# A change to a kernel

A Trainium2 kernel in raw Bass. Each change is traced through the code before it is run; then its result is given, and at the end why.

## The inputs

From the reference program:

~~~python
D_MODEL = 2048
BATCH = 1
SEQ = 256
DEPTH = 1
ATTN_WIDTH = D_MODEL // 2
ATTN_HEAD_DIM = 128
N_ATTN_HEADS = ATTN_WIDTH // ATTN_HEAD_DIM
SSM_WIDTH = D_MODEL - ATTN_WIDTH
SSM_HEAD_DIM = 64
N_SSM_HEADS = SSM_WIDTH // SSM_HEAD_DIM
N_SSM_GROUPS = 2
SSM_HEADS_PER_GROUP = N_SSM_HEADS // N_SSM_GROUPS
D_STATE = 128
SSM_CONV = 4
SSM_CHUNK = 256
SSM_CONV_CH = SSM_WIDTH + 2 * N_SSM_GROUPS * D_STATE
MOBA_BLOCK = 256
MOBA_TOPK = 3
MOBA_Q_CHUNK = 32
REL_BUCKETS = 32
REL_MAX_DIST = 128
FFN_DIM = 5632
FFN_CONV = 3
IN_COLS = 3 * ATTN_WIDTH + 2 * SSM_WIDTH + 2 * N_SSM_GROUPS * D_STATE + N_SSM_HEADS
EPS = 1e-6
GRID_W = 64
MEM_LEN = 256
NA_HEADS = 8
NA_HEAD_DIM = 128
NA_WIDTH = NA_HEADS * NA_HEAD_DIM
NA_ROWS_MAX = 8
NA_COLS = 16
MLA_HEADS = 8
MLA_Q_RANK = 512
MLA_KV_RANK = 256
MLA_NOPE_DIM = 128
MLA_ROPE_DIM = 64
MLA_V_DIM = 128
MLA_QK_DIM = MLA_NOPE_DIM + MLA_ROPE_DIM
MLA_WIDTH = MLA_HEADS * MLA_V_DIM
ROPE_THETA = 10000.0
Q_BLOCK = 128
X_HEADS = 4
def setup_inputs(seed=0):
    out = dict(first_inputs(seed))
    for name, value in second_inputs(seed + 1).items():
        if name != "x":
            out[name + "_2"] = value
    return out
def setup_inputs(seed=0):
    import zlib
    import numpy as np
    out = dict(_drawn_inputs(seed))
    spreads = {}
    factors = {'norm_mix_g': 2.761,
     'conv_ssm_b': 8.0,
     'd_skip': 4.111,
     'ssm_norm_g': 3.47,
     'norm_ffn_g': 3.278,
     'conv_ffn_b': 8.0,
     'ln_mix_2': 2.926,
     'q_norm_2': 8.0,
     'kv_norm_2': 4.916,
     'na_out_norm_2': 5.122,
     'mla_out_norm_2': 5.479,
     'ln_mem_2': 8.0,
     'mem_norm_2': 8.0,
     'ln_ffn_2': 5.037,
     'final_norm_2': 2.789}
    for name, (base, spread) in spreads.items():
        noise = np.random.default_rng([zlib.crc32(name.encode()), seed]).standard_normal(out[name].shape)
        drawn = base * np.exp(spread * noise) if base else spread * noise
        out[name] = __import__('jax').numpy.asarray(drawn.astype(out[name].dtype))
    for name, factor in factors.items():
        out[name] = (out[name] * factor).astype(out[name].dtype)
    return out
~~~

## The kernel

This version passes the check below. Parts that the changes do not touch are left out, as marked.

~~~python
from contextlib import ExitStack
import numpy as np
import concourse.bass as bass
from concourse import mybir
F32 = mybir.dt.float32
F32R = mybir.dt.float32r
I32 = mybir.dt.int32
ALU = mybir.AluOpType
ACT = mybir.ActivationFunctionType
AX_X = mybir.AxisListType.X
P = 128
D = 2048
S = 256
# ... lines 14 to 25 left out
REL = 512
GRID = 64
STREAM = [("xk", 16), ("xv", 16), ("xs", 8), ("dt", 1), ("bz", 12), ("qkv", 24), ("wb", 8), ("wa", 8), ("up", 88), ("down", 44),
# ... lines 29 to 35 left out
H0 = {k: 2 * v for k, v in T0.items()}
GROUPS = [("msum", 1), ("xk", 4), ("xv", 4), ("xs", 2), ("dt", 1), ("bz", 3), ("qkv", 6), ("wb", 4), ("wa", 4), ("up", 22), ("down", 2),
          ("wc", 2), ("wq", 2), ("krot", 1), ("wk", 8), ("uq", 3), ("rot", 1), ("ukv", 4), ("wa2", 6),
          ("wb2", 6), ("xq", 7), ("xo", 7), ("gu", 22), ("down2", 2)]
G0, _g = {}, 0
for _name, _n in GROUPS:
    G0[_name] = _g
# ... lines 43 to 60 left out
VEC = [("c", 16), ("b_ada", 96), ("mix_g", 16), ("attn_g", 8), ("ssm_g", 8), ("cs_w", 48),
       ("cs_b", 12), ("dskip", 8), ("ffn_g", 16), ("cf_b", 88), ("cf_w", 264),
# ... lines 63 to 116 left out
def block_program(nc, stream, ada, xT, memT, vecs, consts, onehot, relb, rpb_dram, fin_row, out, rel_small,
                  rel_dram, k_dram, v_dram):
    ctx = ExitStack()
    with ctx:
        def sb(name, shape, dt=F32):
            return ctx.enter_context(nc.sbuf_tensor(name, shape, dt))
        def sem(name):
            return ctx.enter_context(nc.semaphore(name))
# ... lines 125 to 157 left out
        bias = work[:, 0:1024].rearrange("p (r n) -> p r n", r=2)
# ... lines 159 to 161 left out
        conv = work[:, 0:2048].rearrange("p (r c t) -> p r c t", r=2, t=S)
# ... lines 163 to 165 left out
        ps = ctx.enter_context(nc.psum_tensor("ps", [P, 8, 512], F32))
# ... lines 167 to 172 left out
        row_a, row_b, row_c = rstd[:, 0:S], rstd[:, S:2 * S], rstd[:, 2 * S:3 * S]
        def part(k):
            return stage_v[:, k * S:(k + 1) * S]
        def part2(k):
            return scratch[:, k * S:(k + 1) * S]
        fin_ln = small[:, 48:64]
        fin_sq, fin_v, fin_u, fin_y = small[:, 48:56], small[:, 56:58], small[:, 58:60], small[:, 60:62]
        def res_tok(q):
            return res[:, 4 * q:4 * q + 4, :].rearrange("p (t c) n -> p t (c n)", t=2)
        def turned_quad(q):
            return ps[:, 4 + 2 * (q % 2):6 + 2 * (q % 2), :]
        def tok(i, t):
            return small[:, 40 + 4 * i + t:41 + 4 * i + t]
        def over_chunks(row, n):
            return row.unsqueeze(1).broadcast_to([P, n, S])
        def sq2(k, n=4):
            return sq[:, k % 2, 0:n * S].rearrange("p (c t) -> p c t", t=S)
        def tmp_of(k):
            return tmp[:, k % 2, :].rearrange("p (c t) -> p c t", t=S)
        def head_gain(h):
            return col("na_g", h) if h < 8 else col("mla_g", h - 8)
        def x_out():
            return ps[:, 6:8, :].rearrange("p b (c t) -> p (b c) t", t=S)
        def ffn_pair(p):
            return work[:, 2048 + p % 4 * 512:2560 + p % 4 * 512].rearrange("p (c t) -> p c t", t=S)
        def early(k):
            return arena[:, 10240 + k * S:10240 + (k + 1) * S]
        def ada_part(p):
            return ps[:, 4 + 2 * p:6 + 2 * p, :].rearrange("p b n -> p (b n)")
        def stage(g):
            return arena[:, g * 1024:(g + 1) * 1024]
        s_const, s_vec, first_landed = sem("s_const"), sem("s_vec"), sem("first_landed")
        s_res = [sem(f"s_res{q}") for q in range(4)]
        s_mem = [sem(f"s_mem{q}") for q in range(4)]
        raw_landed = [sem(f"raw_landed{i}") for i in range(RAW)]
        ada_landed = [sem(f"ada_landed{i}") for i in range(4)]
        hi_ready, lo_ready = sem("hi_ready"), sem("lo_ready")
        half_used = sem("half_used")
        evac = [sem("evac0"), sem("evac1")]
        evac_b = sem("evac_b")
        ones_ready = sem("ones_ready")
        ada_used, ada_summed, mod_ready = sem("ada_used"), sem("ada_summed"), sem("mod_ready")
        dve_step = sem("dve_step")
# ... lines 216 to 222 stand in the diff
        spill = [sem(f"spill{g}") for g in range(8)]
        reload_done, y_scaled = sem("reload_done"), sem("y_scaled")
        s_ready, max_ready, exp_done, p_ready = (sem("s_ready"), sem("max_ready"),
                                                 sem("exp_done"), sem("p_ready"))
        pt_ready, pt_copied, o_ready, o_evac = (sem("pt_ready"), sem("pt_copied"),
                                                sem("o_ready"), sem("o_evac"))
        c_ready = sem("c_ready")
        dt_exp, dt_done = sem("dt_exp"), sem("dt_done")
        dt_copied, dt_turned = sem("dt_copied"), sem("dt_turned")
        xt_ready, xt_copied, gram_ready, gram_masked = (sem("xt_ready"), sem("xt_copied"),
                                                        sem("gram_ready"), sem("gram_masked"))
        seg_ready, seg_summed, decay_ready, m_ready, y_ready, y_done = (
            sem("seg_ready"), sem("seg_summed"), sem("decay_ready"), sem("m_ready"),
            sem("y_ready"), sem("y_done"))
        rot_ready, rot_done = sem("rot_ready"), sem("rot_done")
        out_ready, out_scaled, out_own, s_out = sem("out_ready"), sem("out_scaled"), sem("out_own"), sem("s_out")
        s_gain, rt_ready, rt_copied = sem("s_gain"), sem("rt_ready"), sem("rt_copied")
        tok_done, last_y, fsq_ready, fin_ready = sem("tok_done"), sem("last_y"), sem("fsq_ready"), sem("fin_ready")
        sq2_ready, sq2_done = sem("sq2_ready"), sem("sq2_done")
        r_ready, r_summed, row_ready = sem("r_ready"), sem("r_summed"), sem("row_ready")
        tok_ps, tok_ready = sem("tok_ps"), sem("tok_ready")
        last_res, last_sq = sem("last_res"), sem("last_sq")
        wa_pair, log_ready, root_ready = sem("wa_pair"), sem("log_ready"), sem("root_ready")
        fs_ready, fh_ready, fl_ready = sem("fs_ready"), sem("fh_ready"), sem("fl_ready")
        xr_ready, mod_scaled = sem("xr_ready"), sem("mod_scaled")
        lc_ready, two_added = sem("lc_ready"), sem("two_added")
        fg_ready, hsq_ready, gs_ready = sem("fg_ready"), sem("hsq_ready"), sem("gs_ready")
        def col(name, i=0, n=1):
            return vec[:, V0[name] + i:V0[name] + i + n]
        def const(name, a=0, b=None):
            width = dict(CONST)[name]
            return con[:, C0[name] + a:C0[name] + (width if b is None else b)]
        def acc(G):
            return ps[:, 2 * (G % 2):2 * (G % 2) + 2, :].rearrange("p b (c t) -> p (b c) t", t=S)
        def acc_pair(G):
            return ps[:, 2 * (G % 2):2 * (G % 2) + 2, :].rearrange("p f (a t) -> p f a t", a=2)
        def acc_two(g):
            return ps[:, 4 * (g % 2):4 * (g % 2) + 4, :].rearrange("p c (a t) -> p c a t", t=S)
        def low_sums(g):
            return work[:, 2048 + g % 2 * 1024:3072 + g % 2 * 1024].rearrange("p (c t) -> p c t", t=S)
        def acc_tok(G):
            return ps[:, 2 * (G % 2):2 * (G % 2) + 2, :]
# ... lines 265 to 269 left out
        def head_out(u, chunks):
            if chunks == 1:
                return ps[:, 6 + u % 2:7 + u % 2, 0:S]
            return acc(u)[:, 0:chunks, :]
# ... lines 274 to 283 left out
        def _(sp):
            def stream_tile(t, first=False, i=None, step=4):
                if not first:
                    sp.wait_ge(lo_ready, 2 * t - 2 * RAW + 2 if i is None else i * 2 * step + (2 * t - 2 * RAW + 2))
                sp.dma_start(raw[:, t % RAW], stream[t if i is None else i * step + t])\
                  .then_inc(raw_landed[t % RAW], 16)
            def ada_row(n):
                if ADA_LAST[n] is not None:
# ... lines 292 to 371 left out
        def _(pool):
            pool.memset(ones[:, :], 1.0).then_inc(ones_ready, 1)
            def low_part(h, i=None):
                pool.wait_ge(hi_ready, h + 1 if i is None else i * 8 + (h + 1))
# ... lines 376 to 383 left out
        def _(act):
            def hi(h, base):
                n = base if h is None else h + base
                tile_slot = (base // 2) % 4
                count = 16 * (base // 8 + 1)
                if h is None and base == 0:
                    act.wait_ge(first_landed, 16)
                else:
                    act.wait_ge(raw_landed[tile_slot], count if h is None else h * 2 + count)
                if h is not None or base >= SLOTS:
                    act.wait_ge(half_used, n - SLOTS + 1)
                act.copy(w_hi[:, base % 4],
                         raw[:, tile_slot, (base % 2) * HALF:(base % 2 + 1) * HALF]).then_inc(hi_ready, 1)
            def his(base, n, h=None):
                for i in range(n):
                    hi(h, base + i)
            def group_done(halves):
                act.wait_ge(half_used, halves)
            def gained(dst, src, gain, n=4):
                for j in range(n):
                    ins = act.activation(dst[:, j, :], src[:, j, :], ACT.Copy, scale=gain(j))
                return ins
            def square2(k, src, n=4):
                if k >= 2:
                    act.wait_ge(sq2_done, k - 1)
                act.activation(sq2(k, n), src, ACT.Square).then_inc(sq2_ready, 1)
            def res_quad(q):
                return res[:, 4 * q:4 * q + 4, :]
            def operand(name, q, at, free):
                k = tmp_before(name) + q
                act.wait_ge(tmp_ready, k + 1)
                act.wait_ge(half_used, free)
                act.copy(a_hi[:, at:at + 4, :], tmp_of(k)).then_inc(ah_ready, 1)
            def load_bias(u, kind, h):
                slot = bias[:, u % 2, :]
                if kind == "moba":
                    for qt in range(2):
                        src = bass.AP(rel_dram.tensor, h * P * REL + S - 1 - P * qt, [[REL - 1, P], [1, seen(u, qt)]])
                        act.dma_start(slot[:, keys(u, qt)], src).then_inc(bias_landed[u % 2], 16)
                else:
                    act.dma_start(slot, rpb_dram[h]).then_inc(bias_landed[u % 2], 16)
            def exp_head(u):
                act.wait_ge(max_ready, u + 1)
                src = logit[:, u % 2, :] if u < 16 else ps[:, 4 + u % 2, :]
                for qt in range(2):
                    ins = act.activation(prob[:, u % 2, keys(u, qt)], src[:, keys(u, qt)],
                                         ACT.Exp, bias=small[:, 4 * (u % 2) + qt:4 * (u % 2) + qt + 1],
                                         scale=1.0 if u < 16 else 192 ** -0.5,
# ... lines 432 to 441 left out
            def head_operand(u, queries, at, gain, free):
# ... lines 443 to 445 left out
                act.wait_ge(half_used, free)
                act.activation(a_hi[:, at, :], o, ACT.Copy, scale=gain).then_inc(ah_ready, 1)
# ... lines 448 to 451 left out
            act.activation(small[:, 16:32], col("c", 0, 16), ACT.Silu).then_inc(c_ready, 1)
            memory = region(0, 16)
            his(0, 1)
            for q in range(4):
# ... lines 456 to 458 left out
                gained(tmp_of(q), memory[:, 4 * q:4 * q + 4, :], lambda j: col("mem_g", 4 * q + j)).then_inc(tmp_ready, 1)
# ... lines 460 to 468 left out
            def mix_operand(q):
# ... lines 470 to 472 left out
                for j in range(4):
                    c = 4 * q + j
                    ins = act.activation(t[:, j, :], t[:, j, :], ACT.Identity, bias=mod[:, 1, c:c + 1],
                                         scale=mod[:, 0, c:c + 1])
                ins.then_inc(tmp_ready, 1)
                operand("mix", q, 4 * q, 58 + 2 * q)
            for h in range(2, 64):
                hi(None, h + 3)
                if h == 3:
                    square2(2, memory[:, 8:12, :])
                if h == 4:
                    square2(3, memory[:, 12:16, :])
                if h == 6:
                    act.wait_ge(rel_row, 1)
                    act.dma_start(rel_small, tab_row).then_inc(scr_stored, 16)
                if h in (29, 31, 33, 35):
                    q = (29, 31, 33, 35).index(h)
                    act.wait_ge(s_res[q], 16)
                    square2(K0["mix"] + q, res_quad(q))
                if h in (44, 50, 57):
                    g = (44, 50, 57).index(h)
                    group_done(40 + 8 * g)
                    G = G0["xv"] + g
                    if g == 0:
                        act.wait_ge(tok_ready, 1)
                    st = stage(4 + g).rearrange("p (t n) -> p t n", t=2)
                    for t in range(2):
                        ins = act.activation(st[:, t, :], acc_tok(G)[:, t, :], ACT.Copy, scale=tok(0, t))
                    ins.then_inc(evac[G % 2], 1)
                    if g == 2:
                        spill_out(6)
                if h == 61:
                    act.wait_ge(mod_ready, 2)
                    act.wait_ge(mod_scaled, 1)
                    mix_operand(0)
                if h == 62:
                    mix_operand(1)
            group_done(64)
            G = G0["xv"] + 3
            st = stage(7).rearrange("p (t n) -> p t n", t=2)
            for t in range(2):
                ins = act.activation(st[:, t, :], acc_tok(G)[:, t, :], ACT.Copy, scale=tok(0, t))
            ins.then_inc(evac[G % 2], 1)
            mix_operand(2)
            his(67, 1)
            mix_operand(3)
            spill_out(7)
            for g in range(2):
                spill_out(g)
            hx, hb, hq = H0["xs"], H0["bz"], H0["qkv"]
            def rel_rows(j):
# ... lines 524 to 530 stand in the diff
            his(hx + 12, 1)
# ... lines 532 to 542 stand in the diff
            act.activation(dts[:, 3, 0:16], col("alog", 0, 16), ACT.Exp).then_inc(dt_exp, 1)
            his(hb + 16, 3)
            for j in range(2):
                group_done(hb + 16 + 8 * j)
                G = G0["bz"] + 1 + j
                if j == 0:
                    act.wait_ge(ada_used, ADA_Z)
                act.activation(z_r[:, 4 * j:4 * j + 4, :], acc(G), ACT.Silu).then_inc(evac[G % 2], 1)
                if j == 0:
                    his(hb + 19, 8)
            for g in (0, 1, 4, 5):
                act.wait_ge(spill[g], 16)
            def qkv_out(g):
                G = G0["qkv"] + g
                group_done(hq + 8 * g + 8)
                if g == 2:
                    act.wait_ge(spill[2], 16)
                    act.wait_ge(spill[3], 16)
                if g == 0:
                    act.wait_ge(ada_used, ADA_Q)
                if g < 4:
                    act.copy(region(0, 16)[:, 4 * g:4 * g + 4, :], acc(G)).then_inc(evac[G % 2], 1)
                else:
                    j = g - 4
                    act.copy(v_r[:, :, 512 * j:512 * j + 512], acc_tok(G)).then_inc(evac[G % 2], 1)
            def mixs_high(q):
                act.wait_ge(y_scaled, q + 1)
                act.wait_ge(half_used, hq + 46 + 2 * q)
                act.copy(a_hi[:, 8 + 4 * q:12 + 4 * q, :], z_r[:, 4 * q:4 * q + 4, :]).then_inc(ah_ready, 1)
            def beside(a, b):
                for h in range(a, b):
                    hi(None, h + 3)
                    if h in (hq + 5, hq + 7):
                        spill_out(2 + (h - hq - 5) // 2)
                    if h == hq + 9:
                        act.wait_ge(scr_stored, 16)
                    if h in (hq + 9, hq + 11, hq + 13, hq + 15):
                        rel_rows((h - hq - 9) // 2)
                    if h + 1 == H0["wb"]:
                        mixs_high(1)
                    if h + 2 == H0["wb"]:
                        mixs_high(0)
                    if h < H0["wb"] and (h + 1 - hq) % 8 == 0:
                        qkv_out((h - hq) // 8)
            def segment_in(h):
# ... lines 588 to 590 left out
                act.activation(r[:, 0:S], tri, ACT.Copy, scale=dts[:, 11, h:h + 1])
                act.activation(r[:, S:S + P], tri[:, 0:P], ACT.Copy, scale=dts[:, 11, 16 + h:17 + h])\
# ... lines 593 to 617 left out
            def moba_operand(u):
                head_operand(u, q_r[:, u, :], u, col("attn_g", u), hq + 41 + u // 2)
# ... lines 620 to 655 left out
            act.activation(row_b, ps[:, 4, 0:S], ACT.Ln, scale=1.0 / D, bias=small[:, 36:37]).then_inc(log_ready, 1)
            act.wait_ge(log_ready, 1)
            act.activation(row_a, row_b, ACT.Exp, scale=-0.5).then_inc(root_ready, 1)
            for c in range(16):
                act.wait_ge(fs_ready, c + 1)
                if c == 0:
                    act.wait_ge(half_used, hu)
                act.activation(a_hi[:, c, :], ffn_pair(c // 2)[:, c % 2, :], ACT.Identity, bias=mod[:, 4, c:c + 1])\
                   .then_inc(fh_ready, 1)
            his(hu + 4, 4)
            def ffn_silu(par, G, i=None):
                act.wait_ge(evac[G % 2], G // 2 + 1 if i is None else i + (G // 2 + 1))
                act.activation(conv[:, par, 0:2, :], conv[:, par, 0:2, :], ACT.Silu).then_inc(silu_ready, 1)
            def hidden_high(name, n):
# ... lines 670 to 675 left out
                act.wait_ge(half_used, H0[name] + (2 * n - 6 if n < 2 else 4 * (n - 1) + late))
# ... lines 677 to 691 left out
            def second_sums(name, g, i=None):
                halves = H0[name] + 8 * g + 8
                act.wait_ge(half_used, halves if i is None else i * 16 + halves)
                taken = g - 1 if name == "up" else 22 + g - 3
                if taken > 0:
                    act.wait_ge(two_added, taken if i is None else i * 2 + taken)
# ... lines 698 to 722 left out
            def fin_squares(q):
                square2(K0["lnmix"] + 2 * q, res_quad(q))
                act.wait_ge(sq2_ready, K0["lnmix"] + 2 * q + 1)
                gained(res_quad(q), res_quad(q), lambda j: col("fin_g", 4 * q + j)).then_inc(fg_ready, 1)
# ... lines 727 to 750 left out
            gained(ckv_r[:, 0:4, :], ckv_r[:, 0:4, :], lambda j: col("q_g", j)).then_inc(tmp_ready, 1)
# ... lines 752 to 755 left out
            gained(ckv_r[:, 4:6, :], ckv_r[:, 4:6, :], lambda j: col("kv_g", j), 2).then_inc(tmp_ready, 1)
# ... lines 757 to 765 left out
            def side(i):
                if i == 2:
                    act.wait_ge(tmp_ready, t_qkv + 1)
                    act.wait_ge(half_used, hw2 + 58)
                    act.copy(a_hi[:, 8:12, :], ckv_r[:, 0:4, :]).then_inc(ah_ready, 1)
                if i == 3:
                    act.wait_ge(tmp_ready, t_qkv + 2)
                    act.wait_ge(half_used, hw2 + 59)
                    act.copy(a_hi[:, 12:14, :], ckv_r[:, 4:6, :]).then_inc(ah_ready, 1)
                if i in (14, 15):
# ... lines 776 to 780 left out
                    for t in range(2):
                        ins = act.activation(v2_r[:, t, 512 * j:512 * j + 512], acc_tok(G)[:, t, :], ACT.Copy,
                                             scale=tok(1, t))
# ... lines 784 to 800 left out
            hb2, hx = H0["wb2"], H0["xq"]
# ... lines 802 to 809 left out
            def operand_of(name, q, from_, free, gain):
                residual_ready(from_)(q)
                with_gain(name, q, lambda j: col(gain, 4 * q + j))
# ... lines 813 to 820 left out
            for q in range(2, 4):
                operand_of("lnmem", q, "wb2", hx, "lnmem_g")
            his(hx + 4, 2)
            square2(K0["lnmem"] + 2, res_quad(2))
            his(hx + 6, 1)
            square2(K0["lnmem"] + 3, res_quad(3))
            his(hx + 7, 4)
            def exp_x(u):
                act.wait_ge(max_ready, u + 1)
                for qt in range(2):
                    ins = act.activation(prob[:, u % 2, qt * S:(qt + 1) * S], ps[:, 4, qt * S:(qt + 1) * S],
                                         ACT.Exp, bias=small[:, 4 * (u % 2) + qt:4 * (u % 2) + qt + 1],
                                         scale=512 ** -0.5,
# ... lines 834 to 838 left out
            def xo_high(q, src):
                act.wait_ge(half_used, hx + 29 + q)
                act.copy(a_hi[:, 4 * q:4 * q + 4, :], src).then_inc(ah_ready, 1)
            for x in range(4):
                h0 = hx + 8 * x + 8
# ... lines 844 to 860 left out
                else:
                    act.wait_ge(half_used, hx + 32)
# ... lines 863 to 867 left out
            def ffn_gain(q):
                residual_ready("xo")(q)
                with_gain("lnffn", q, lambda j: col("lnffn_g", 4 * q + j))
# ... lines 871 to 889 left out
            def gate_silu(par, g, i=None):
                act.wait_ge(gs_ready, g + 1 if i is None else i * 2 + (g + 1))
                act.activation(conv[:, par, 0:2, :], conv[:, par, 0:2, :], ACT.Silu).then_inc(silu_ready, 1)
# ... lines 893 to 906 left out
            def gate_two(g, i=None):
                h = None if i is None else i * 16
# ... lines 909 to 934 left out
            def fin2_scaled(t):
                act.wait_ge(fin_ready, t + 1)
                for q in range(2):
                    y = res_tok(q)[:, t, :]
                    act.activation(y, y, ACT.Copy, scale=fin_y[:, t:t + 1]).then_inc(out_scaled if q == 0 else out_own, 1)
# ... lines 940 to 952 left out
        def _(pe):
            def wait_half(h, i=None, step=0):
                pe.wait_ge(lo_ready, h + 1 if i is None else i * step + (h + 1))
            def wait_high(h, i=None, step=0):
                pe.wait_ge(hi_ready, h + 1 if i is None else i * step + (h + 1))
            def half_T(h, out4, c0, first, last, chunks=4, i=None, step=0):
# ... lines 959 to 961 left out
                for k in range(2):
                    for f in range(chunks):
                        o, w = out4[:, f, :], cols(k, f)
                        pe.matmul(o, w_hi[:, h % SLOTS, w], a_hi[:, c0 + k, :], start=first and k == 0 and f % 2 == 0,
# ... lines 966 to 973 left out
                mm.then_inc(half_used, 1)
            def half_chunks(h, g, c0, first, last, chunks_ready):
# ... lines 976 to 978 left out
                for k in range(2):
                    pe.wait_ge(fh_ready, chunks_ready + k)
                    for f in range(4):
                        pe.matmul(acc_two(g)[:, f, 0, :], w_hi[:, h % SLOTS, cols(k, f)], a_hi[:, c0 + k, :],
                                  start=first and k == 0, stop=False, skip_group_check=True)
# ... lines 984 to 992 left out
                mm.then_inc(half_used, 1)
            def half_two(h, g, c0, first, last, i=None, step=0, turned=0):
# ... lines 995 to 997 left out
                for k in range(2):
                    for f in range(4):
                        pe.matmul(acc_two(g + turned)[:, f], w_hi[:, h % SLOTS, cols(k, f)], a_both[:, c0 + k],
                                  start=first and k == 0, stop=False, skip_group_check=True)
# ... lines 1002 to 1006 left out
                mm.then_inc(half_used, 1)
            def half_pair(h, G, c0, first, last):
# ... lines 1009 to 1011 left out
                for k in range(4):
                    for f in range(2):
                        pe.matmul(acc_pair(G)[:, f], w_hi[:, h % SLOTS, cols(k, f)], a_both[:, c0 + k],
                                  start=first and k == 0, stop=False, skip_group_check=True)
# ... lines 1016 to 1020 left out
                mm.then_inc(half_used, 1)
# ... lines 1022 to 1027 left out
            def group_two(name, g, i=None):
                G, h0 = G0[name] + g, H0[name] + 8 * g
                n = G // 2
                pe.wait_ge(evac[G % 2], n if i is None else i + n)
                for s in range(8):
                    half_two(h0 + s, g, 2 * s, s == 0, s == 7, i, 16, int(name == "gu"))
            def half_N(h, out2, c0, first, last, i=None, step=0):
                wait_high(h, i, step)
                for k in range(2):
                    for t in range(2):
                        w, a = slice(k * 512, k * 512 + 512), slice(t * P, (t + 1) * P)
                        pe.matmul(out2[:, t, :], a_hi[:, c0 + k, a], w_hi[:, h % SLOTS, w],
                                  start=first and k == 0, stop=False, skip_group_check=True)
# ... lines 1041 to 1048 left out
                mm.then_inc(half_used, 1)
            def al_quad(k):
                pe.wait_ge(al_ready, k)
            def group(kind, G, h0, al=None, i=None, chunks=4):
                n = G // 2
                pe.wait_ge(evac[G % 2], n if i is None else i + n) if (i is not None or n) else None
                for s in range(8):
                    if al is not None and s % 2 == 0:
                        al_quad(al + s // 2 + 1)
                    if kind == "T":
                        half_T(h0 + s, acc(G), 2 * s, s == 0, s == 7, chunks, i, 16)
                    else:
                        half_N(h0 + s, acc_tok(G), 2 * s, s == 0, s == 7, i, 16)
            def groups(kind, name, a, b, al=None):
                G, h = G0[name], H0[name]
                if al is not None:
# ... lines 1065 to 1074 left out
            def half_of(kind, name, n, per=8, c0=0, al=None):
# ... lines 1076 to 1079 left out
                if al is not None and s % 2 == 0:
                    al_quad(al + s // 2 + 1)
                if kind == "T":
                    half_T(h, acc(G), c0 + 2 * s, s == 0, s == per - 1)
# ... lines 1084 to 1101 left out
            def transposed(src, o):
                for t in range(2):
                    mm = pe.transpose(o[:, t * P:(t + 1) * P], src[:, t * P:(t + 1) * P], ident)
# ... lines 1105 to 1130 left out
            groups("T", "xs", 0, 2, al=al_before("mix"))
# ... lines 1132 to 1142 left out
            mm.then_inc(half_used, 2)
# ... lines 1144 to 1149 left out
            for n in range(24):
# ... lines 1151 to 1154 left out
                half_of("T", "bz", n)
# ... lines 1156 to 1164 left out
            pe.wait_ge(silu_ready, 2)
# ... lines 1166 to 1174 left out
            pe.wait_ge(silu_ready, 3)
# ... lines 1176 to 1302 left out
            for p in range(2):
                for s in range(4):
# ... lines 1305 to 1307 left out
                    for k in range(2):
                        for f in range(2 * p, 2 * p + 2):
                            w = slice(k * 512 + f * P, k * 512 + (f + 1) * P)
                            o, c = acc(G)[:, f, :], 2 * s + k
# ... lines 1312 to 1317 left out
                    if p == 1:
                        mm.then_inc(half_used, 1)
# ... lines 1320 to 1351 left out
            def down(name, hs0):
# ... lines 1353 to 1355 left out
                def step(half, n, i, first, last):
                    par = n % 2
                    base_n = base + 4 * n
                    pe.wait_ge(hl_ready, hs0 + n + 1 if i is None else i * 2 + (hs0 + n + 1))
                    for s in range(4):
                        cg, kp = s // 2, s % 2
                        if first and kp == 0 and half == 0:
                            c = cg if name == "down" else 0
                            pe.wait_ge(evac[sets[c]], (G + c) // 2)
                        if first and kp == 0 and half == 1 and name == "down2":
                            pe.wait_ge(evac[sets[1]], (G + 1) // 2)
                        if first and s == 0 and half == 0 and name == "down":
                            pe.wait_ge(mod_ready, len(ADA_ORDER))
                        if first and kp == 0 and half == 1 and name == "down":
                            pe.wait_ge(evac[sets[cg]], (G + cg) // 2 + 1)
                        if name == "down":
                            half_two(base_n + s, cg, par * 4 + 2 * kp, first and kp == 0, last and kp == 1, i, 8)
                        else:
                            half_N(base_n + s, outs_tok[half][cg], par * 4 + 2 * kp, first and kp == 0,
# ... lines 1375 to 1423 left out
            def win2_half(n):
# ... lines 1425 to 1438 left out
                if g < 6:
                    half_T(h, acc(G), c0, s == 0, s == 7, 3 if g == 1 else 4)
                else:
                    half_N(h, acc_tok(G), c0, s == 0, s == 7)
            def rotate(name, G, chunks):
                pe.wait_ge(evac[G % 2], G // 2)
                for j, c in enumerate(chunks):
                    mm = pe.matmul(acc(G)[:, j, :], const("rot"), ckv_r[:, c, :], start=True, stop=True,
# ... lines 1447 to 1471 left out
            def side(i):
                for h in BESIDE2[i]:
# ... lines 1474 to 1479 left out
                    elif h < H0["ukv"]:
# ... lines 1481 to 1486 left out
                        half_T(h, acc(G), 8 + 2 * s, s == 0, s == 1)
                    elif h < H0["wa2"]:
# ... lines 1489 to 1493 left out
                        if n < 2:
                            half_T(h, acc(G), 12, True, True)
# ... lines 1496 to 1501 left out
            def mix_half(name, heads, n, c0):
# ... lines 1503 to 1511 left out
                half_T(h, acc(G), c0 + 2 * s, s == 0, s == 3)
# ... lines 1513 to 1632 left out
        def _(dve):
            linked = [0]
            def link(ins):
                linked[0] += 1
                ins.then_inc(dve_step, 1)
            def settle(extra=None):
                dve.wait_ge(dve_step, linked[0] if extra is None else extra + linked[0])
# ... lines 1640 to 1675 left out
            def ada_mod(s, bank=7, at=0):
                dve.wait_ge(ada_summed, s + 1)
                sl = ADA_ORDER[s]
                dve.tensor_tensor(mod[:, s, :], ps[:, bank, at:at + 16], col("b_ada", 16 * sl, 16), ALU.add)\
                   .then_inc(mod_ready, 1)
                dve.wait_ge(mod_ready, s + 1)
                if sl in (1, 4):
                    g = col("mix_g" if sl == 1 else "ffn_g", 0, 16)
# ... lines 1684 to 1706 left out
            def add_up(k, dst, n=4):
                dve.wait_ge(sq2_ready, k + 1)
                dve.tensor_reduce(dst, sq2(k, n).rearrange("p c t -> p t c"), AX_X, ALU.add).then_inc(sq2_done, 1)
# ... lines 1710 to 1712 left out
            def low(name, q, at, src):
                dve.wait_ge(ah_ready, al_before(name) + q + 1)
                dve.tensor_tensor(a_lo[:, at:at + 4, :], src, a_hi[:, at:at + 4, :].bitcast(F32),
# ... lines 1716 to 1725 left out
            def out_rows(dst, G, row, halves, n=4):
                dve.wait_ge(half_used, halves)
                dve.tensor_tensor(dst, acc(G)[:, 0:n, :], over_chunks(row, n), ALU.mult).then_inc(evac[G % 2], 1)
            def pair_rows(dst, G, row, halves):
                dve.wait_ge(half_used, halves)
                hi, lo = acc_pair(G)[:, :, 0, :], acc_pair(G)[:, :, 1, :]
                link(dve.tensor_tensor(dst, hi, over_chunks(row, 2), ALU.mult))
                link(dve.tensor_tensor(lo, lo, over_chunks(row, 2), ALU.mult))
                settle()
                dve.tensor_tensor(dst, lo, dst, ALU.add).then_inc(evac[G % 2], 1)
            def pair_residual(q, s, G, halves, row=None):
                dve.wait_ge(half_used, halves)
                hi, lo = acc_pair(G)[:, :, 0, :], acc_pair(G)[:, :, 1, :]
                r = res[:, 4 * q + 2 * s:4 * q + 2 * s + 2, :]
                if row is not None:
# ... lines 1741 to 1753 left out
            def front(u):
                dve.wait_ge(s_ready, u + 1)
                src = ps[:, 4 + u % 2, :]
                neg = small[:, 4 * (u % 2):4 * (u % 2) + 2]
                lo = keys(u, 0).start
                if u < 16:
                    b = bias[:, u % 2, :]
# ... lines 1761 to 1764 left out
                    link(dve.scalar_tensor_tensor(out=logit[:, u % 2, lo:512], in0=src[:, lo:512], scalar=HD ** -0.5,
                                                  in1=b[:, lo:512], op0=ALU.mult, op1=ALU.add))
                    settle()
                    src = logit[:, u % 2, :]
                if lo:
                    for qt in range(2):
                        ins = dve.tensor_reduce(neg[:, qt:qt + 1], src[:, keys(u, qt)], AX_X, ALU.max, negate=True)
                else:
                    ins = dve.tensor_reduce(neg, src.rearrange("p (q k) -> p q k", q=2), AX_X, ALU.max, negate=True)
# ... lines 1774 to 1776 left out
                    ins = dve.tensor_scalar(neg, neg, 192 ** -0.5, None, ALU.mult)
                ins.then_inc(max_ready, 1)
            def back(u):
                dve.wait_ge(exp_done, u + 1)
                r = small[:, 32 + 2 * (u % 2):34 + 2 * (u % 2)]
                link(dve.reciprocal(r, small[:, 8 + 4 * (u % 2):10 + 4 * (u % 2)]))
                settle()
                for qt in range(2):
                    o = prob[:, u % 2, keys(u, qt)]
                    ins = dve.tensor_scalar(o, o, r[:, qt:qt + 1], None, ALU.mult)
                ins.then_inc(p_ready, 1)
            def head_low(u, at, gain, n):
                dve.wait_ge(ah_ready, n)
                dve.scalar_tensor_tensor(out=a_lo[:, at, :], in0=ps[:, 6 + u % 2, 0:S], scalar=gain,
                                         in1=a_hi[:, at, :].bitcast(F32), op0=ALU.mult, op1=ALU.subtract)\
                   .then_inc(al_ready, 1)
            def heads_sum(n, src, dst):
                dve.wait_ge(hsq_ready, n)
                dve.tensor_reduce(dst, src.rearrange("p c t -> p t c"), AX_X, ALU.add).then_inc(r_ready, 1)
            def residual(q, src, halves, signal, gate=None):
                dve.wait_ge(half_used, halves)
                r = res[:, 4 * q:4 * q + 4, :]
                if gate is None:
                    ins = dve.tensor_tensor(r, src, r, ALU.add)
                else:
                    for j in range(4):
                        ins = dve.scalar_tensor_tensor(out=r[:, j, :], in0=src[:, j, :],
                                                       scalar=mod[:, gate, 4 * q + j:4 * q + j + 1],
                                                       in1=r[:, j, :], op0=ALU.mult, op1=ALU.add)
                ins.then_inc(signal, 1)
            def hidden_low(hs0, n):
                dve.wait_ge(hs_ready, hs0 + n + 1)
                quad, a = n % 11, (n % 2) * 4
                dve.tensor_tensor(a_lo[:, a:a + 4, :], hidden[:, 4 * quad:4 * quad + 4, :],
                                  a_hi[:, a:a + 4, :].bitcast(F32), ALU.subtract).then_inc(hl_ready, 1)
            def down(name, hs0, residual_of, between):
                for n in range(2, 22):
                    if n == 12:
                        for c in range(2):
                            G = G0[name] + c
                            residual_of(c, H0[name] + 42 + 2 * c, evac[G % 2])
                    hidden_low(hs0, n)
                    between(n)
# ... lines 1820 to 1832 stand in the diff
                        if shift < taps - 1:
                            link(ins)
                ins.then_inc(signal, 1)
# ... lines 1836 to 1845 stand in the diff
            dve.memset(small[:, 36:37], EPS)
            dve.wait_ge(s_vec, 16)
            dve.tensor_tensor(fin_ln, col("fin_g", 0, 16), col("lnmix_g", 0, 16), ALU.mult)
            dve.wait_ge(c_ready, 1)
            for q in range(4):
                low_of_ring("mem", q, 4 * q)
            add_up(0, early(0))
            add_up(1, early(1))
            ada_rows(2)
            dve.wait_ge(rel_ps, 1)
            settle()
            dve.tensor_copy(tab_row[:, 0:S], ps[0:8, 1, 0:S]).then_inc(rel_row, 1)
            add_up(2, early(2))
            add_up(3, early(3))
            parts_ready(3)
            ada_rows(4)
            v, u = ps[:, 7, 0:S], ps[:, 7, S:2 * S]
            means("mem", (v, D))
            root(v, u, row_c)
            dve.engine_nop().then_inc(row_ready, 1)
            def boundary(s):
                ada_mod(s)
                if s == 0:
                    tok_copy(0, 1)
            for h in range(7, 64):
                if h % 8 == 0 and h <= 32:
                    g = h // 8 - 1
                    G = G0["xk"] + g
                    st = stage(g).rearrange("p (c t) -> p c t", t=S)
                    out_rows(st, G, row_c, h)
                if h in (30, 32, 34, 36):
                    q = (h - 30) // 2
                    add_up(K0["mix"] + q, early(q))
                    if q == 3:
                        parts_ready(7)
                if h == 40:
                    boundary(0)
                if h == 43:
                    means("mix", (ps[:, 6, 0:S], D))
                    root(ps[:, 6, 0:S], ps[:, 6, S:2 * S], row_a)
                if h == 62:
                    boundary(1)
                ada_rows(rows_by(h))
# ... lines 1889 to 1898 left out
            hx, hb, hq, hw, ha = H0["xs"], H0["bz"], H0["qkv"], H0["wb"], H0["wa"]
# ... lines 1900 to 1902 left out
            rows_to(hx + 5)
            conv_ssm("xs", 0, 0, 0)
            rows_to(hx + 11)
            conv_ssm("xs", 1, 1, 1)
            G = G0["dt"]
            dve.wait_ge(half_used, H0["dt"] + 2)
            dve.tensor_copy(dt_row, acc_tok(G)[0:16, 0, 0:S]).then_inc(dt_copied, 1)
            rows_to(hb + 3)
            dve.wait_ge(dt_turned, 1)
            for t in range(2):
                ins = dve.tensor_tensor(dts[:, 0, 16 * t:16 * t + 16], acc_tok(G)[:, 1, 16 * t:16 * t + 16],
                                        col("dtb", 0, 16), ALU.add)
# ... lines 1915 to 1918 left out
            rows_to(hb + 5)
            conv_ssm("bz", 0, 2, 0)
            rows_to(hb + 15)
# ... lines 1922 to 1955 left out
            rows_to(hb + 23)
# ... lines 1957 to 1972 left out
            def gate_y(c):
                dve.wait_ge(y_ready, 2 * c + 2)
                o = head_state(c)
                link(dve.scalar_tensor_tensor(out=o, in0=xs_r[:, c, :], scalar=col("dskip", c), in1=o,
# ... lines 1977 to 1997 left out
            for c in range(8):
                g = c // 4
                ins = dve.scalar_tensor_tensor(out=z_r[:, c, :], in0=z_r[:, c, :], scalar=col("ssm_g", c),
# ... lines 2001 to 2003 left out
            def moba_low(u):
                head_low(u, u, col("attn_g", u), moba_at(u) + 1)
            def mixs_low(q):
                low("mixs", q, 8 + 4 * q, z_r[:, 4 * q:4 * q + 4, :])
            def residual_part(name, q, gate):
                G = G0[name] + q
                residual(q, acc(G), H0[name] + 4 * q + 4, evac[G % 2], gate)
# ... lines 2011 to 2040 left out
            def wa_out(q, a, b):
# ... lines 2042 to 2044 left out
                else:
                    dve.wait_ge(half_used, ha + 4 * q + 4)
                for j in range(a, b):
                    o = acc(G)[:, j, :]
# ... lines 2049 to 2052 left out
                return dve.tensor_tensor(res_quad(q)[:, a:b, :], acc(G)[:, a:b, :], res_quad(q)[:, a:b, :], ALU.add)
# ... lines 2054 to 2098 left out
            def both_sums(g, n, i=None, turned=0):
                dve.wait_ge(lc_ready, n + 1 if i is None else i * 2 + (n + 1))
                o = acc_two(g + turned)[:, :, 0, :]
                dve.tensor_tensor(o, o, low_sums(g), ALU.add).then_inc(two_added, 1)
                dve.wait_ge(two_added, n + 1 if i is None else i * 2 + (n + 1))
            def up_conv(g, i=None, extra=None):
                G = G0["up"] + g
                both_sums(g, g, i)
                if g >= 2:
                    dve.wait_ge(hid_ready, g - 1 if i is None else i * 2 + (g - 1))
                def column(name, n, k):
                    if i is None:
                        return col(name, n)
                    return vec[:, bass.ds(i * k + (V0[name] + n), 1)]
                convolve(conv[:, g % 2], acc_two(g)[:, :, 0, :], lambda c, t: column("cf_w", 12 * g + 3 * c + t, 24),
                         lambda c: column("cf_b", 4 * g + c, 8), 3, evac[G % 2], extra)
            def up_gate(g, i=None):
                base = 3 + g + 1
                dve.wait_ge(silu_ready, base if i is None else i * 2 + base)
                o = hidden[:, 2 * g:2 * g + 2, :] if i is None else hidden[:, bass.ds(i * 4 + 2 * g, 2), :]
                dve.tensor_tensor(o, conv[:, g % 2, 0:2, :], conv[:, g % 2, 2:4, :], ALU.mult)\
# ... lines 2120 to 2136 left out
            def up_turn(g0, i=None):
                for g in range(g0, g0 + 2):
                    up_conv(g, i, None if i is None else i * PER_TURN)
# ... lines 2140 to 2158 left out
            def residual_row(q, src, halves, signal, count, row):
                dve.wait_ge(half_used, halves)
                t = scratch.rearrange("p (c t) -> p c t", t=S)
                link(dve.tensor_tensor(t, src, over_chunks(row, 4), ALU.mult))
                settle()
                dve.tensor_tensor(res_quad(q), res_quad(q), t, ALU.add).then_inc(signal, 1)
                dve.wait_ge(signal, count)
# ... lines 2166 to 2174 left out
            def gated_out(q, halves, signal):
                dve.wait_ge(half_used, halves)
# ... lines 2177 to 2186 left out
                ins.then_inc(signal, 1)
# ... lines 2188 to 2216 left out
            def win2_out(dst, g):
                for s in range(2):
                    pair_rows(dst[:, 2 * s:2 * s + 2, :], win2_pair(g, s), row_a, hw2 + 8 * g + 4 * s + 4)
            win2_out(q_r[:, 0:4, :], 2)
            def rotated(n, G, chunks):
                sc = scratch[:, 0:chunks * S].rearrange("p (c t) -> p c t", t=S)
                dve.wait_ge(rot_ready, n)
                dve.tensor_tensor(sc, acc(G)[:, 0:chunks, :], over_chunks(const("sin"), chunks), ALU.mult)\
# ... lines 2225 to 2236 left out
            def turned_in_banks(n, G, chunks):
# ... lines 2238 to 2241 left out
                o = acc(G)[:, 0:chunks, :]
# ... lines 2243 to 2256 left out
            def out_tok(dst, G, i, halves):
                dve.wait_ge(half_used, halves)
                for t in range(2):
                    ins = dve.tensor_scalar(dst[:, t, :], acc_tok(G)[:, t, :], tok(i, t), None, ALU.mult)
                ins.then_inc(evac[G % 2], 1)
            out_tok(v_r[:, :, 0:512], win2_group(6), 0, hw2 + 56)
            hq2, hk2, ha2, hb2, hx = H0["uq"], H0["ukv"], H0["wa2"], H0["wb2"], H0["xq"]
            def mix_out(name, g, row):
                G = G0[name] + g
                residual_row(g, acc(G), H0[name] + 4 * g + 4, evac[G % 2], G // 2 + 1, row)
# ... lines 2267 to 2339 left out
            def xo_low(q, src):
                low("xo", q, 4 * q, src)
            def xq_pair(x, s):
                pair_rows(qx_r[:, 4 * x + 2 * s:4 * x + 2 * s + 2, :], pair_group("xq", x, s), row_c,
                          hx + 8 * x + 4 * s + 4)
            for x in range(4):
                u = 24 + x
                if x == 0:
                    out_rows(qx_r[:, 0:4, :], G0["xq"], row_c, hx + 8)
# ... lines 2349 to 2371 left out
            residual(0, acc(G), ho + 8, evac[G % 2])
# ... lines 2373 to 2391 left out
            def gu_sums(g):
                return acc(G0["gu"] + g) if g < 2 else acc_two(g + 1)[:, :, 0, :]
            def gate_rows(g, i=None):
                if g < 2:
                    dve.wait_ge(half_used, hg + 8 * g + 8)
                else:
                    both_sums(g, 22 + g - 2, i, 1)
                dve.tensor_tensor(conv[:, g % 2, 0:2, :], gu_sums(g)[:, 0:2, :], over_chunks(row_a, 2), ALU.mult)\
                   .then_inc(gs_ready, 1)
            def swiglu(g, i=None):
                G, base = G0["gu"] + g, 25 + g + 1
                dve.wait_ge(silu_ready, base if i is None else i * 2 + base)
                o = hidden[:, 2 * g:2 * g + 2, :] if i is None else hidden[:, bass.ds(i * 4 + 2 * g, 2), :]
                dve.tensor_tensor(o, gu_sums(g)[:, 2:4, :], conv[:, g % 2, 0:2, :], ALU.mult)\
# ... lines 2406 to 2420 left out
            def token_out(q, halves, signal):
                dve.wait_ge(half_used, halves)
                for t in range(2):
                    ins = token_residual(q, t, ps[:, 4 + 2 * q:6 + 2 * q, :])
                ins.then_inc(signal, 1)
# ... lines 2426 to 2482 left out
def _in_pairs(w, first=0, last=None):
    w = [w[:, 512 * g:512 * g + 512] for g in range(w.shape[1] // 512)]
    last = len(w) if last is None else last
    return np.concatenate([_tiles(c, 256, 8) if first <= g < last else _tiles(c) for g, c in enumerate(w)])
# ... lines 2487 to 2491 left out
    both = np.stack([gate.reshape(k, -1, 256), value.reshape(k, -1, 256)], axis=2)
# ... lines 2493 to 2498 left out
    after = (p[:, None] > p[None, :]).astype(np.float32)
# ... lines 2500 to 2526 left out
def _layout(a):
# ... lines 2528 to 2554 left out
    parts = {"c": _cols(a["c"][0]), "b_ada": _cols(a["b_ada"][0]), "mix_g": _cols(a["norm_mix_g"][0]),
             "attn_g": _cols(a["attn_norm_g"][0]), "ssm_g": _cols(a["ssm_norm_g"][0]), "cs_w": csw,
             "cs_b": _cols(a["conv_ssm_b"][0]), "dskip": _cols(np.repeat(a["d_skip"][0], 64)),
# ... lines 2558 to 2586 left out
~~~

## The check

Each version is built for the chip and then run in the instruction-level simulator with its race detector on. The run must end, and the outputs must be finite and agree with the reference within bounds. A version can fail by a data race, a semaphore race, a deadlock, NaN or inf, wrong values, a read of memory that it has not written, or a refusal by the build. The simulator fills memory that was never written with NaN and refuses most reads of bytes that still belong to an earlier tile. The race detector takes semaphore waits and drains, with what follows from them, as order. Queue order serves between TensorE's matmuls and transposes, except in the row-tile case below; on another engine it does not order a compute instruction's write after an earlier compute instruction's read, whatever the distance. It also counts as data races, when nothing orders them, two engines on one PSUM bank and 32-partition quadrant, reads included; two matmuls from different row tiles of one tiling mode into one bank and quadrant; and two Pool instructions in which different Q7 cores both read or both write the same 16 partitions, the cores being counted from each operand's start partition. A wait on an engine's compute instruction covers its earlier compute instructions. Most reads of SBUF or PSUM bytes last written under another tensor's name are refused, padding included.

## Change 1, to the kernel above

~~~diff
--- before.py
+++ after.py
@@ -216,7 +216,7 @@
         fold_ready, dts_ready, zsq_ready = sem("fold_ready"), sem("dts_ready"), sem("zsq_ready")
         tmp_ready, ah_ready, al_ready = sem("tmp_ready"), sem("ah_ready"), sem("al_ready")
         hid_ready, hs_ready, hl_ready = sem("hid_ready"), sem("hs_ready"), sem("hl_ready")
-        silu_ready = sem("silu_ready")
+        silu_ready, tap_ready = sem("silu_ready"), sem("tap_ready")
         scr_stored, rel_landed = sem("scr_stored"), sem("rel_landed")
         rel_ps, rel_row = sem("rel_ps"), sem("rel_row")
         bias_landed = [sem("bias_landed0"), sem("bias_landed1")]
@@ -524,7 +524,15 @@
                 dst = bass.AP(rel_dram.tensor, 2 * j * P * REL, [[REL, P], [P * REL, 2], [1, REL]])
                 src = bass.AP(rel_small.tensor, 2 * j * REL, [[0, P], [REL, 2], [1, REL]])
                 act.dma_start(dst, src).then_inc(scr_stored, 16)
-            his(hx + 4, 8)
+            def first_taps(name, g, j, par):
+                act.wait_ge(half_used, H0[name] + 8 * g + 8)
+                for c in range(4):
+                    act.activation(conv[:, par, c, :], acc(G0[name] + g)[:, c, :], ACT.Identity,
+                                   scale=col("cs_w", 4 * (4 * j + c) + 3), bias=col("cs_b", 4 * j + c))\
+                       .then_inc(tap_ready, 1)
+            his(hx + 4, 7)
+            first_taps("xs", 0, 0, 0)
+            his(hx + 11, 1)
             def conv_silu(G, dst, par):
                 act.wait_ge(evac[G % 2], G // 2 + 1)
                 act.activation(dst, conv[:, par], ACT.Silu).then_inc(silu_ready, 1)
@@ -532,11 +540,15 @@
             for g in range(6, 8):
                 act.wait_ge(spill[g], 16)
             conv_silu(G0["xs"], xs_r[:, 0:4, :], 0)
-            his(hx + 13, 8)
+            his(hx + 13, 6)
+            first_taps("xs", 1, 1, 1)
+            his(hx + 19, 2)
             conv_silu(G0["xs"] + 1, xs_r[:, 4:8, :], 1)
             for g in range(4, 6):
                 spill_out(g)
-            his(hb + 3, 13)
+            his(hb + 3, 8)
+            first_taps("bz", 0, 2, 0)
+            his(hb + 11, 5)
             conv_silu(G0["bz"], bc_r[:, :, :], 0)
             act.wait_ge(dt_done, 1)
             act.activation(dts[:, 2, :], dts[:, 1, :], ACT.Exp)
@@ -1820,13 +1832,17 @@
                 for c in range(2):
                     if name == "down":
                         residual_of(2 + c, H0[name] + 86 + 2 * c, evac_b)
-            def convolve(dst, src, w, b, taps, signal, extra=None):
-                for c in range(4):
-                    link(dve.tensor_scalar(dst[:, c, :], src[:, c, :], w(c, taps - 1), b(c), ALU.mult,
-                                           ALU.add))
+            def convolve(dst, src, w, b, taps, signal, extra=None, first=None):
+                if first is None:
+                    for c in range(4):
+                        link(dve.tensor_scalar(dst[:, c, :], src[:, c, :], w(c, taps - 1), b(c), ALU.mult,
+                                               ALU.add))
                 for shift in range(1, taps):
-                    settle(extra)
+                    if first is None or shift > 1:
+                        settle(extra)
                     for c in range(4):
+                        if first is not None and shift == 1:
+                            dve.wait_ge(tap_ready, first + c // 2 * 2 + 2)
                         ins = dve.scalar_tensor_tensor(out=dst[:, c, shift:S], in0=src[:, c, 0:S - shift],
                                                        scalar=w(c, taps - 1 - shift),
                                                        in1=dst[:, c, shift:S], op0=ALU.mult, op1=ALU.add)
@@ -1836,10 +1852,8 @@
             def conv_ssm(name, g, j, par):
                 G = G0[name] + g
                 dve.wait_ge(half_used, H0[name] + 8 * g + 8)
-                if j == 2:
-                    dve.wait_ge(silu_ready, 1)
                 convolve(conv[:, par], acc(G), lambda c, t: col("cs_w", 4 * (4 * j + c) + t),
-                         lambda c: col("cs_b", 4 * j + c), 4, evac[G % 2])
+                         lambda c: col("cs_b", 4 * j + c), 4, evac[G % 2], first=4 * j)
             G = G0["msum"]
             dve.engine_nop().then_inc(evac[G % 2], 1)
             link(dve.memset(tab_row[:, S:REL], MASKED))
~~~

### Trace

1. The diff, hunk by hunk.
- Semaphores: `tap_ready` is added.
- ACT, xs group 0: `first_taps` is defined. It reads `acc(G)` in PSUM and writes `conv[:, par, c, :]`, part of `work`. `his(hx + 4, 8)` becomes 7 halves, the taps, then 1 half.
- ACT, xs group 1 and bz group 0: `his(hx + 13, 8)` becomes 6 + taps + 2, and `his(hb + 3, 13)` becomes 8 + taps + 5.
- DVE `convolve`: with `first` set, the four `tensor_scalar` instructions and the first `settle` go, and a wait on `tap_ready` comes in at shift 1.
- DVE `conv_ssm`: `dve.wait_ge(silu_ready, 1)` for j == 2 is removed and `first=4 * j` is passed.

2. Group numbers. From GROUPS: msum 0, xk 1-4, xv 5-8, xs 9-10, dt 11, bz 12-14. `acc(9)` is banks 2-3, `acc(10)` and `acc(12)` are banks 0-1. A chunk has 256 fp32, so c = 0, 1 share the first bank of the pair and c = 2, 3 the second.

3. Counts on `tap_ready`. Only ACT increments it, once per chunk, in the order j = 0, 1, 2. Totals after the calls are 4, 8, 12. DVE waits for `first + c // 2 * 2 + 2`: j = 0 gives 2, 2, 4, 4; j = 1 gives 6, 6, 8, 8; j = 2 gives 10, 10, 12, 12. Each value means that the tap of its chunk and of its bank neighbour has completed, since ScalarE's queue is strict FIFO. Every wait can be met by one sequence of increments only.

4. Can ACT and DVE be on one bank at once? DVE's shift 1, c = 0 reads `src[:, 0, 0:S - 1]` in the pair's first bank. It starts at 2, when both ACT reads of that bank are over; ACT may then be in the second bank. The Trainium skill's PSUM page says that different banks do not collide. At c = 2 DVE waits for 4, so the second bank is free of ACT too. A wait of first + c + 1 would have collided at c = 0; the rounding to pairs closes this. DVE's dt reads use G = 11, banks 2-3, while the xs1 and bz0 taps read banks 0-1.

5. PE against the new reads. `first_taps` waits for `half_used` at H0 + 8g + 8, the value that `conv_ssm` itself uses, so all eight halves of the group are done. Reuse of the banks waits for `evac[G % 2]`, which DVE raises on its last instruction (c = 3, shift 3). That instruction follows the wait on first + 4, so `evac` covers the ACT reads. For G = 9 this is the fifth increment of `evac[1]`, and PE's G = 11 needs 11 // 2 = 5. For G = 10 it makes `evac[0]` 6 (G = 0, 2, 4, 6, 8, 10), and G = 12 needs 6.

6. Could the ACT wait deadlock the weight stream? `hi` uses slot `base % 4` and waits for `half_used` at n - SLOTS + 1; with four slots hi(hx + 11) waits for hx + 8. The taps before it wait for the same hx + 8, and halves up to hx + 10 are already issued, so PE has its eight. H0["bz"] is hx + 16 + 2 = hx + 18. The xs1 taps wait for hx + 16 after halves up to hx + 18 are issued; hi(hx + 19) needs hx + 16 as well. The bz taps wait for hb + 8 after hb + 10, and hi(hb + 11) needs hb + 8. No half is delayed that PE needs for the awaited count. The halves still run without gap: 4-10, 11; 12; 13-18, 19-20; hb + 3 = hx + 21 to hb + 10; hb + 11 to hb + 15; then hb + 16.

7. The other direction of the cycle. DVE's `conv_ssm` on xs0 waits for taps that ACT issues before `conv_silu`, which waits for DVE's `evac`. Taps xs1 come before `conv_silu(G0["xs"] + 1, ...)`, and taps bz before the bz one. PE's bz0 needs `evac[0]` at 6, hence taps 8, issued before any of `his(hb + 3, 8)`. `dt_done` is awaited by ACT only after the bz silu, and DVE's dt work precedes its bz convolution. No cycle appears.

8. Does the removed `silu_ready` wait leave a write after read open? The bz taps have par = 0, so ACT overwrites `conv[:, 0]`, which ACT's `conv_silu(G0["xs"], xs_r[:, 0:4, :], 0)` read. ACT queue order does not order that. A chain is needed. After both silus ACT issues `his(hb + 3, 8)`, each incrementing `hi_ready`. PE's halves up to hb + 7 need those copies; `wait_half` counts `lo_ready`, for which pool waits on `hi_ready`, and `wait_high` counts it directly. The waits inside `half_T` are in omitted lines, but `half_N` prints `wait_high(h, i, step)` and the operands are those copies. PE then raises `half_used` to hb + 8, and `first_taps` waits for exactly that. A wait on an ACT copy covers the earlier silu, so silu, copy, matmul, `half_used`, tap is ordered.

9. The same question on DVE. Its shift 1 for bz writes `conv[:, 0, c, 1:S]` after `tap_ready` at 10, raised by ACT instructions behind the silu. The removed wait is subsumed. DVE's own writes for xs0 are behind `evac[1]` at 5, for which ACT waited before the silu, so ACT's tap write follows them.

10. Who used `work[:, 0:2048]` before the first tap, now that ACT and not DVE writes first? The views near `conv` are partly left out. `groups("T", "xs", 0, 2, al=al_before("mix"))` makes PE wait for all four mix quads of `al_ready`, raised by DVE, before `half_used` reaches hx + 8. The tap thus follows DVE's work up to the last mix `low`, and earlier ACT reads are covered by the `hi_ready` chain of step 8. The printed ada rows go on beside the convolutions; their buffers are in omitted lines and no printed line puts them in `conv`.

11. Removed `settle`: does shift 1 miss a DVE result? Its inputs are `dst` from ACT, under `tap_ready`, and PSUM. Shift 1 and shift 2 instructions are still linked (`shift < taps - 1`, taps = 4), and `settle(extra)` precedes shifts 2 and 3. `linked[0]` is counted as instructions are emitted, so fewer links keep it exact. `up_conv` passes no `first`, so its links per turn and PER_TURN stay.

12. Column 0 of each chunk is now written by ACT alone and read by ACT's silu. The order is tap, `tap_ready`, DVE, `evac`, silu wait, which closes the same-engine read after write.

13. Values and legality. The weight index is `4 * (4 * j + c) + 3`, equal to `w(c, taps - 1)` with taps 4; the bias is `cs_b` at 4j + c, as before. The Trainium skill's ScalarE page gives func(scale * in + bias) with [P, 1] pointers, so Identity gives the same affine in fp32. ScalarE may read PSUM, the output is fp32 SBUF, and a column scale and bias with Identity already stand in `mix_operand`. ACT has read `vec` columns since `col("c", 0, 16)`.

14. Weighing. No fault is found. The riskiest access is ACT's bz tap writing `conv[:, 0]` after its own silu read with the explicit wait gone; `act.wait_ge(half_used, H0[name] + 8 * g + 8)` closes it through `hi_ready`. The bank sharing is closed by `first + c // 2 * 2 + 2`. What remains is the omitted aliasing of `work`. The forecast is a pass.

Verdict before the run: it passes the check (chance of passing: 88 in 100).

### Result

The version passed the check. It also gave the right result on a Trainium2 chip.

## Why change 1 passed

A near version failed with a data race:

~~~text
PsumBankConflict: PSUM bank conflict (core 0): DVE READ(ps) and the earlier Activation READ(ps) both use PSUM bank 2, partitions 0-31, and nothing orders them: the earlier instruction is Activation instruction #143 and engine DVE is only synchronized with Activation instructions through #142.
Prior Instruction I-1372 : ACT Activation out=[dt.float32@work_set+256:[[4096, 128], [1, 256]]] in=[dt.float32@ps_set+1280:[[4096, 128], [1, 256]], dt.float32@vec_set+193:[[714, 128], [1, 1]], dt.float32@vec_set+151:[[714, 128], [1, 1]], 0] func=ActivationFunctionType.Identity  update:S[tap_ready]++1
[cut]
~~~

From that version to this one:

~~~diff
--- before.py
+++ after.py
@@ -1843,5 +1843,5 @@
                     for c in range(4):
                         if first is not None and shift == 1:
-                            dve.wait_ge(tap_ready, first + c + 1)
+                            dve.wait_ge(tap_ready, first + c // 2 * 2 + 2)
                         ins = dve.scalar_tensor_tensor(out=dst[:, c, shift:S], in0=src[:, c, 0:S - shift],
                                                        scalar=w(c, taps - 1 - shift),
~~~

The place most easily broken is the PSUM bank that ACT and DVE now both read. `first_taps` reads `acc(G0[name] + g)[:, c, :]` on ACT while DVE's shift 1 reads the same chunks. A chunk is 256 fp32, so two share a 512-fp32 bank. `dve.wait_ge(tap_ready, first + c // 2 * 2 + 2)` gives 2, 2, 4, 4 for j = 0: DVE enters a bank only after both ACT reads of it, while ACT may be in the next bank.

The near version waited for `first + c + 1`, which is 1 at c = 0. The message names the ACT read at `ps_set+1280`, written to `work_set+256`. That is chunk 1 of group xs 0, the second half of bank 2 (1024 to 1535). DVE was synchronized only through #142, one ACT instruction short of #143, the tap of chunk 1. The data were right-ordered per chunk; the bank was not. The rule, that two engines may not be unordered on one bank and quadrant, reads included, comes from the message and agrees with the Trainium skill's PSUM page.

The dropped `silu_ready` wait is replaced by the `half_used` wait in `first_taps`, reached through ACT's later `hi_ready` copies. The version passed in the simulator, and the chip also gave the right result.

The trace in hindsight. The forecast was right. Step 4 decided it: it derived that waits rounded to bank pairs are safe and that `first + c + 1` would collide at c = 0, the near version's failure. The recount of groups, `evac`, halves and `tap_ready` agrees. Step 6 took four slots from `base % 4`, since the value of SLOTS is left out; step 8 rested on omitted waits in `half_T`, and step 10 on omitted views of `work`. The pass settles these doubts for the simulator's checks; the chip run shows only a right result there.

To carry over. When part of a PSUM read moves to another engine with per-chunk signals, check that each wait covers every chunk in the same 2 KiB bank, not only the chunk about to be read, even where both engines only read.
